# A change to a kernel

A Trainium2 kernel in Tile. Each change is traced through the code before it is run; then its result is given, and at the end why.

## The inputs

From the reference program:

~~~python
D_MODEL = 2048
BATCH = 1
SEQ = 256
DEPTH = 1
HEAD_DIM = 128
A_HEADS = 4
A_WIDTH = A_HEADS * HEAD_DIM
A_BLOCK = 256
A_TOPK = 3
A_QCHUNK = 32
RPE_BUCKETS = 32
RPE_MAX_DIST = 128
B_HEADS = 4
B_DK = 128
B_DV = 256
B_KWIDTH = B_HEADS * B_DK
B_VWIDTH = B_HEADS * B_DV
B_LOWRANK = 16
B_GATE_NORM = 16.0
B_CHUNK = 64
C_GROUPS = 4
C_GROUP_DIM = 128
C_WIDTH = C_GROUPS * C_GROUP_DIM
C_CHUNK = 128
N_BRANCH = 3
D_FF = 4 * D_MODEL
EPS = 1e-6
NEG_INF = -1e30
IN_WIDTHS = (A_WIDTH, A_WIDTH, A_WIDTH, B_KWIDTH, B_KWIDTH, B_VWIDTH, B_VWIDTH, B_LOWRANK, C_WIDTH, C_WIDTH, D_MODEL, D_MODEL, D_MODEL)
IN_WIDTH = sum(IN_WIDTHS)
kernel_name = "hybrid_moba_gla_gmlp_block"
_first_inputs = setup_inputs
_narrow_inputs = setup_inputs
~~~

The reference program's inputs, by name, type and shape:

~~~text
x: float32 [1, 256, 2048]
rpe_table: float32 [32, 4]
norm1_g: float32 [1, 2048]
w_in: float32 [1, 2048, 11792]
q_norm_g: float32 [1, 128]
k_norm_g: float32 [1, 128]
gla_lr_w: float32 [1, 16, 512]
gla_lr_b: float32 [1, 512]
gla_out_g: float32 [1, 256]
sg_ln_g: float32 [1, 512]
sg_ln_b: float32 [1, 512]
sg_w: float32 [1, 4, 128, 128]
sg_b: float32 [1, 4, 128]
w_br_a: float32 [1, 512, 2048]
w_br_b: float32 [1, 1024, 2048]
w_br_c: float32 [1, 512, 2048]
w_o: float32 [1, 2048, 2048]
norm2_g: float32 [1, 2048]
w_ff1: float32 [1, 2048, 8192]
w_ff2: float32 [1, 8192, 2048]
~~~

## The kernel

This version passes the check below.

~~~python
import math
from contextlib import ExitStack
import numpy as np
import concourse.bass as bass
import concourse.tile as tile
from concourse import mybir
from concourse._compat import with_exitstack
from concourse.masks import make_identity
F32 = mybir.dt.float32
F32R = mybir.dt.float32r
I32 = mybir.dt.int32
AF = mybir.ActivationFunctionType
ALU = mybir.AluOpType
AX = mybir.AxisListType
P = 128
T = 256
NT = 2
D = 2048
KT = D // P
HD = 128
NH = 4
DV = 256
CH = 64
LR = 16
FF = 4 * D
NB = 32
EPS = 1e-6
NEG = -1e30
GW = 512
KQ = 2
KL = 4
XC = 512
ORDERED = {mybir.EngineType.PE, mybir.EngineType.Activation, mybir.EngineType.DVE, mybir.EngineType.SP}
NT4 = 8
C_QA, C_KA, C_VA = 0, 512, 1024
C_QB, C_KB, C_VB, C_RB = 1536, 2048, 2560, 3584
C_LR = 4608
C_VC = 4624 + 512
C_GATE = 5648
PADS = (56, 24, 56)
ORDER = "P0 P1 P2 S3 P4 S5 S6 P7".split()
ORDER_O = "P0 P1 P6 P7 S2 P4 S3 P5".split()
ORDER_G = "P0 P1 S2 S3 P4 S5 S6 P7".split()
def seven_of(order):
    return [int(c[1]) for c in order if c[0] == "S"]
def rpe_onehot():
    n = np.arange(T - 1, -1, -1)
    exact = NB // 2
    nf = np.maximum(n, 1).astype(np.float32)
    large = exact + (np.log(nf / exact) / math.log(128 / exact) * (NB - exact)).astype(np.int32)
    b = np.where(n < exact, n, np.minimum(large, NB - 1))
    return (np.arange(NB)[:, None] == b[None, :]).astype(np.float32)
@with_exitstack
def trunk(ctx: ExitStack, tc: tile.TileContext, x, rpe_table, norm1_g, w_in, q_norm_g, k_norm_g,
          gla_lr_w, gla_lr_b, gla_out_g, sg_ln_g, sg_ln_b, sg_w, sg_b, w_br_a, w_br_b, w_br_c,
          w_o, norm2_g, w_ff1, w_ff2, onehot, out):
    nc = tc.nc
    mm = nc.tensor.matmul
    cpool = ctx.enter_context(tc.tile_pool(name="cpool", bufs=1))
    acts = ctx.enter_context(tc.tile_pool(name="acts", bufs=1))
    gpool = ctx.enter_context(tc.tile_pool(name="gpool", bufs=1))
    cpool.tile([P, PADS[0]], F32, name="pad0")
    gpool.tile([P, PADS[1]], F32, name="pad1")
    rpad = ctx.enter_context(tc.tile_pool(name="rpad", bufs=1, side="right"))
    rpad.tile([P, PADS[2]], F32, name="pad2")
    w_ctx = tc.tile_pool(name="wpool", bufs=3, side="right")
    wpool = w_ctx.__enter__()
    early_ctx = tc.tile_pool(name="early", bufs=1)
    early = early_ctx.__enter__()
    psum = ctx.enter_context(tc.tile_pool(name="psum", bufs=8, space=bass.MemoryType.PSUM))
    dpool = ctx.enter_context(tc.tile_pool(name="dpool", bufs=1, space=bass.MemoryType.DRAM))
    def bank(name):
        return psum.tile([P, 512], F32, tag="ps", name=name)
    V_N2, V_Q, V_K, V_SB = 0, KT, KT + 1, KT + 2
    NV = V_SB + NH
    rows1 = early.tile([KT, P], F32, name="rows1")
    h = cpool.tile([P, NT, D], F32, name="h")
    ident = cpool.tile([P, P], F32, name="ident")
    make_identity(nc, ident)
    rows2 = early.tile([NV, P], F32, name="rows2")
    nc.gpsimd.dma_start(rows2[V_N2:V_N2 + KT, :], norm2_g.rearrange("o (k p) -> (o k) p", p=P))
    nc.gpsimd.dma_start(rows2[V_Q:V_Q + 1, :], q_norm_g)
    nc.gpsimd.dma_start(rows2[V_K:V_K + 1, :], k_norm_g)
    nc.gpsimd.dma_start(rows2[V_SB:V_SB + NH, :], sg_b[0])
    rpe = early.tile([NB, NH], F32, name="rpe")
    nc.gpsimd.dma_start(rpe, rpe_table)
    oneh = early.tile([NB, T], F32, name="oneh")
    nc.gpsimd.dma_start(oneh, onehot)
    lrwb = early.tile([LR + 1, 512], F32, name="lrwb")
    nc.gpsimd.dma_start(lrwb[:LR, :], gla_lr_w[0])
    nc.gpsimd.dma_start(lrwb[LR:LR + 1, :], gla_lr_b)
    og = early.tile([P, DV], F32, name="og")
    nc.gpsimd.dma_start(og, gla_out_g.to_broadcast([P, DV]))
    lng = early.tile([P, 512], F32, name="lng")
    nc.gpsimd.dma_start(lng, sg_ln_g.to_broadcast([P, 512]))
    lnb = early.tile([P, 512], F32, name="lnb")
    nc.gpsimd.dma_start(lnb, sg_ln_b.to_broadcast([P, 512]))
    sgw = early.tile([P, NH, P], F32, name="sgw")
    nc.gpsimd.dma_start(sgw, sg_w[0].rearrange("g t s -> t g s"))
    def tri(name, op, pat, cm):
        t = early.tile([P, P], F32, name=name)
        nc.gpsimd.memset(t, 1.0)
        nc.gpsimd.affine_select(out=t, in_=t, compare_op=op, fill=0.0, base=0,
                                pattern=[[pat, P]], channel_multiplier=cm)
        return t
    upper = tri("upper", ALU.is_ge, 1, -1)
    cum = tri("cum", ALU.is_ge, 1, -1)
    nc.gpsimd.memset(cum[0:CH, CH:P], 0.0)
    rest = tri("rest", ALU.is_gt, -1, 1)
    nc.gpsimd.memset(rest[CH:P, 0:CH], 0.0)
    cum_r = early.tile([P, P], F32R, name="cum_r")
    nc.gpsimd.tensor_copy(cum_r, cum)
    rest_r = early.tile([P, P], F32R, name="rest_r")
    nc.gpsimd.tensor_copy(rest_r, rest)
    cind = early.tile([P, 2], F32, name="cind")
    nc.gpsimd.memset(cind, 0.0)
    nc.gpsimd.memset(cind[0:CH, 0:1], 1.0)
    nc.gpsimd.memset(cind[CH:P, 1:2], 1.0)
    def v3(t, a):
        return t.rearrange("p (a b) -> p a b", a=a)
    pending = []
    def later(fn=None):
        pending.append(fn)
    def step():
        if pending:
            fn = pending.pop(0)
            if fn is not None:
                fn()
    def drain():
        while pending:
            step()
    def rsqrt(dst, a, shape):
        s = early.tile(shape, F32, tag=f"rs_s{shape[1]}", name="rs_s", bufs=2)
        nc.scalar.activation(s, a, AF.Sqrt)
        nc.vector.reciprocal(dst, s)
        t = early.tile(shape, F32, tag=f"rs_t{shape[1]}", name="rs_t", bufs=2)
        nc.vector.tensor_mul(t, dst, dst)
        nc.vector.tensor_mul(t, t, a)
        nc.vector.tensor_scalar(t, t, -0.5, 1.5, op0=ALU.mult, op1=ALU.add)
        nc.vector.tensor_mul(dst, dst, t)
    def split_ps(dst, ps, scale=None):
        hi, lo = dst[..., 0:T], dst[..., T:2 * T]
        if scale is None:
            nc.scalar.activation(hi, ps, AF.Copy)
            nc.vector.tensor_tensor(lo, ps, hi.bitcast(F32), ALU.subtract)
        else:
            n = scale.shape[1]
            for j in range(n):
                nc.scalar.activation(hi[:, j, :], ps[:, j, :], AF.Copy, scale=scale[:, j:j + 1])
            for j in range(n):
                nc.vector.scalar_tensor_tensor(lo[:, j, :], ps[:, j, :], scale[:, j:j + 1], hi[:, j, :].bitcast(F32),
                                               op0=ALU.mult, op1=ALU.subtract)
    def fetch(src, r0, c0, w, parts=1, half=None):
        raw = wpool.tile([P, KL, GW], F32, tag="wraw", name="wraw", bufs=3)
        per = KL // parts
        for j in range(0, KL, per):
            rj = r0 + j * P
            if half is not None and 2 * j == KL:
                half()
            nc.sync.dma_start(raw[:, j:j + per, :w],
                              src[rj:rj + per * P, c0:c0 + w].rearrange("(k p) c -> p k c", p=P))
        return raw
    def split_w(raw, j0, w, parts=1):
        hi = wpool.tile([P, KQ, GW], F32R, tag="whi", name="whi", bufs=3)
        lo = wpool.tile([P, KQ, GW], F32R, tag="wlo", name="wlo", bufs=3)
        per = KQ // parts
        for j in range(0, KQ, per):
            src = raw[:, j0 + j:j0 + j + per, :w]
            nc.scalar.activation(hi[:, j:j + per, :w], src, AF.Copy)
            nc.vector.tensor_tensor(lo[:, j:j + per, :w], src, hi[:, j:j + per, :w].bitcast(F32), ALU.subtract)
        return hi, lo
    def weights(src, r0, nk, c0, w):
        for l in range(0, nk, KL):
            raw = fetch(src, r0 + l * P, c0, w)
            for j in range(0, KL, KQ):
                yield split_w(raw, j, w)
    def products(ps, act, k0, q, nk, hi, lo, w):
        for tt in range(NT):
            for j in range(KQ):
                k = q * KQ + j
                xh = act[:, k0 + k, tt * P:(tt + 1) * P]
                xl = act[:, k0 + k, T + tt * P:T + (tt + 1) * P]
                mm(ps[tt][:, :w], xh, hi[:, j, :w], start=(k == 0), stop=False)
                mm(ps[tt][:, :w], xh, lo[:, j, :w], start=False, stop=False)
                mm(ps[tt][:, :w], xl, hi[:, j, :w], start=False, stop=(k == nk - 1))
    def group_a(src, r0, nk, c0, w, act, k0=0):
        ps = [bank(f"ga{tt}") for tt in range(NT)]
        for q, (hi, lo) in enumerate(weights(src, r0, nk, c0, w)):
            products(ps, act, k0, q, nk, hi, lo, w)
            step()
        return ps
    def transpose4(ps, srcs):
        for i, s in enumerate(srcs):
            nc.tensor.transpose(ps[:, i * P:(i + 1) * P], s, ident)
    def columns(rows, n, name):
        ps = bank("cols")
        nc.tensor.transpose(ps[:, :n], rows, ident[:n, :n])
        t = cpool.tile([P, n], F32, name=name)
        nc.vector.tensor_copy(t, ps[:, :n])
        return t
    g1 = []
    xT = acts.tile([P, KT, 2 * T], F32R, tag="act0", name="xT")
    yT = acts.tile([P, KT, 2 * T], F32R, tag="act1", name="yT")
    def xt_pair(kp):
        ps = bank("xt")
        transpose4(ps, [h[:, tt, (2 * kp + j) * P:(2 * kp + j + 1) * P] for j in range(2) for tt in range(NT)])
        split_ps(xT[:, 2 * kp:2 * kp + 2, :], v3(ps, 2), g1[0][:, 2 * kp:2 * kp + 2])
    def load_x(c0, c1):
        nc.sync.dma_start(h[:, :, c0:c1], x[0, :, c0:c1].rearrange("(t p) c -> p t c", p=P))
    rb = early.tile([NB, NH, P], F32, name="rb")
    def first_group(c0):
        with tc.manual_schedule(engines=ORDERED):
            ps = [bank(f"ga{tt}") for tt in range(NT)]
            wts = {}
            warm = early.tile([P, 1], F32, name="warm")
            nc.vector.memset(warm, 1.0)
            nc.scalar.activation(warm, warm, AF.Sqrt)
            load_x(0, 256)
            nc.sync.dma_start(rows1, norm1_g.rearrange("o (k p) -> (o k) p", p=P))
            g1.append(columns(rows1, KT, "g1"))
            for q in range(KT // KQ + 1):
                if q < KT // KQ:
                    if q == 0:
                        raw = fetch(w_in[0], 0, c0, 512, parts=KL, half=lambda: load_x(256, 512))
                    elif q % 2 == 0:
                        load_x(q * 256, q * 256 + 512)
                        raw = fetch(w_in[0], q * KQ * P, c0, 512, parts=2)
                    xt_pair(q)
                    wts[q] = split_w(raw, q % 2 * KQ, 512, parts=KQ)
                    if q >= 4:
                        squares(q - 4)
                if q:
                    products(ps, xT, 0, q - 1, KT, *wts.pop(q - 1), 512)
            stats()
            cols = columns(rows2, NV, "cols")
            nc.vector.tensor_copy(rb, rpe.rearrange("b (h o) -> b h o", o=1).to_broadcast([NB, NH, P]))
        return ps, cols
    br_ctx = tc.tile_pool(name="br", bufs=1)
    br = br_ctx.__enter__()
    def t4(name):
        return br.tile([P, 1024], F32, tag="t4", name=name, bufs=NT4)
    def mask4(m):
        return m.bitcast(I32).rearrange("p (o t) -> p o t", o=1).to_broadcast([P, NH, P])
    r = gpool.tile([P, NT], F32, name="r")
    rq = early.tile([P, NT], F32, name="rq")
    rh = early.tile([P, NT], F32, name="rh")
    ssq = early.tile([P, NT, D // XC], F32, name="ssq")
    def squares(c):
        for tt in range(NT):
            junk = early.tile([P, XC], F32, tag="junk", name="junk")
            nc.scalar.activation(junk, h[:, tt, c * XC:(c + 1) * XC], AF.Square, accum_out=ssq[:, tt, c:c + 1])
    def stats():
        a = early.tile([P, NT], F32, name="st_a")
        nc.vector.tensor_reduce(out=a, in_=ssq, axis=AX.X, op=ALU.add)
        nc.vector.tensor_scalar(a, a, 1.0 / D, EPS, op0=ALU.mult, op1=ALU.add)
        rsqrt(r, a, [P, NT])
        nc.vector.tensor_scalar(rq, r, HD ** -0.5, None, op0=ALU.mult)
        nc.vector.tensor_mul(rh, r, r)
        nc.vector.tensor_scalar(rh, rh, 1.0 / HD, None, op0=ALU.mult)
    bias = [br.tile([P, NH, (tt + 1) * P], F32, name=f"bias{tt}") for tt in range(NT)]
    BW = 3 * P
    def bias_rows():
        bdram = dpool.tile([P, NH, BW], F32, name="bdram")
        for hp in range(2):
            ps = bank("pbias")
            for j in range(2):
                mm(ps[:, j * T:(j + 1) * T], rb[:, 2 * hp + j, :], oneh, start=True, stop=True)
            brow = v3(t4("brow")[:, :2 * BW], 2)
            nc.vector.memset(brow[:, :, T:], NEG)
            nc.vector.tensor_copy(brow[:, :, :T], v3(ps, 2))
            nc.gpsimd.dma_start(bdram[:, 2 * hp:2 * hp + 2, :], brow)
        for tt in range(NT):
            nc.gpsimd.dma_start(bias[tt], bass.AP(tensor=bdram.tensor, offset=bdram.offset + T - 1 - tt * P,
                                                  ap=[[NH * BW - 1, P], [BW, NH], [1, (tt + 1) * P]]))
    qk = {}
    def qk_norm(which, pqk, vg):
        sq, s8 = t4("sq"), early.tile([P, NT * NH], F32, tag="s8", name="s8", bufs=2)
        for tt in range(NT):
            nc.scalar.activation(sq[:, tt * 512:(tt + 1) * 512], pqk[tt], AF.Square)
        nc.vector.tensor_reduce(out=s8, in_=v3(sq, NT * NH), axis=AX.X, op=ALU.add)
        for tt in range(NT):
            sl = s8[:, tt * NH:(tt + 1) * NH]
            nc.vector.tensor_scalar(sl, sl, rh[:, tt:tt + 1], EPS, op0=ALU.mult, op1=ALU.add)
        r8 = early.tile([P, NT * NH], F32, tag="r8", name="r8", bufs=2)
        rsqrt(r8, s8, [P, NT * NH])
        qn = t4("qn")
        for tt in range(NT):
            sl = r8[:, tt * NH:(tt + 1) * NH]
            nc.vector.tensor_scalar(sl, sl, r[:, tt:tt + 1], None, op0=ALU.mult)
            nc.vector.tensor_tensor(v3(qn[:, tt * 512:(tt + 1) * 512], NH), v3(pqk[tt], NH),
                                    sl.rearrange("p (h o) -> p h o", o=1).to_broadcast([P, NH, HD]), ALU.mult)
        qk[which] = dst = v3(t4(which), NH)
        def turn(tt):
            ps = bank("qkt")
            transpose4(ps, [qn[:, (tt * NH + hh) * P:(tt * NH + hh + 1) * P] for hh in range(NH)])
            nc.scalar.activation(dst[:, :, tt * P:(tt + 1) * P], v3(ps, NH), AF.Copy, scale=cols[:, vg:vg + 1])
        later()
        later(lambda: turn(0))
        later(lambda: turn(1))
    sc, pT = {}, {}
    def scores(qi):
        n = (qi + 1) * P
        sc[qi] = s = br.tile([P, NH, n], F32, name=f"sc{qi}") if qi == 0 else v3(t4("sc1"), NH)
        per = 512 // n
        for b in range(NH // per):
            ps = bank("psc")
            for j in range(per):
                hh = b * per + j
                mm(ps[:, j * n:(j + 1) * n], qk["qT"][:, hh, qi * P:(qi + 1) * P], qk["kT"][:, hh, 0:n],
                   start=True, stop=True)
            nc.vector.scalar_tensor_tensor(s[:, b * per:(b + 1) * per, :], v3(ps, per), HD ** -0.5,
                                           bias[qi][:, b * per:(b + 1) * per, :], op0=ALU.mult, op1=ALU.add)
        nm = early.tile([P, NH], F32, tag="nm", name="nm", bufs=2)
        nc.vector.tensor_reduce(out=nm, in_=s, axis=AX.X, op=ALU.max, negate=True)
        sm = early.tile([P, NH], F32, tag="sm", name="sm", bufs=2)
        for hh in range(NH):
            nc.scalar.activation(s[:, hh, :], s[:, hh, :], AF.Exp, bias=nm[:, hh:hh + 1], accum_out=sm[:, hh:hh + 1])
        nc.vector.reciprocal(sm, sm)
        for hh in range(NH):
            nc.vector.tensor_scalar(s[:, hh, :], s[:, hh, :], sm[:, hh:hh + 1], None, op0=ALU.mult)
    def probs_t(qi, si):
        if si not in pT:
            pT[si] = v3(t4("pT0"), NH) if si == 0 else br.tile([P, NH, P], F32, name="pT1")
        ps = bank("ppt")
        transpose4(ps, [sc[qi][:, hh, si * P:(si + 1) * P] for hh in range(NH)])
        t0 = (qi - si) * P
        nc.scalar.activation(pT[si][:, :, t0:t0 + P], v3(ps, NH), AF.Copy)
    def attend(hp, va):
        ps = bank("pya")
        for j in range(2):
            hh = 2 * hp + j
            o = ps[:, j * T:(j + 1) * T]
            mm(o, va[:, 0, hh * P:(hh + 1) * P], pT[0][:, hh, :], start=True, stop=False, skip_group_check=True)
            mm(o[:, P:T], va[:, 1, hh * P:(hh + 1) * P], pT[1][:, hh, :], start=False, stop=True,
               skip_group_check=True)
        split_ps(yT[:, 2 * hp:2 * hp + 2, :], v3(ps, 2))
    pqa, cols = first_group(C_QA)
    qk_norm("qT", pqa, V_Q)
    pka = group_a(w_in[0], 0, KT, C_KA, 512, xT)
    qk_norm("kT", pka, V_K)
    later(bias_rows)
    pva = group_a(w_in[0], 0, KT, C_VA, 512, xT)
    va = v3(t4("va"), NT)
    for tt in range(NT):
        nc.scalar.activation(va[:, tt, :], pva[tt], AF.Copy, scale=r[:, tt:tt + 1])
    lrs = early.tile([P, NT, LR], F32, name="lrs")
    lrT = early.tile([LR + 1, T], F32, name="lrT")
    nc.vector.memset(lrT, 1.0)
    dec = early.tile([P, NT, NH, 2], F32, name="dec")
    G16 = 1.0 / 16.0
    dk = {}
    def lr_turn():
        ps = bank("lrt")
        for tt in range(NT):
            nc.tensor.transpose(ps[:LR, tt * P:(tt + 1) * P], lrs[:, tt, :], ident)
        nc.vector.tensor_copy(lrT[:LR, :], ps[:LR, :T])
    def log_sig():
        dk["la"] = la = v3(t4("la"), NT)
        pz = [bank("pz") for tt in range(NT)]
        sp = v3(t4("sp"), NT)
        for tt in range(NT):
            mm(pz[tt], lrT[:, tt * P:(tt + 1) * P], lrwb, start=True, stop=True)
        for tt in range(NT):
            nc.scalar.activation(sp[:, tt, :], pz[tt], AF.Abs)
        nc.scalar.activation(sp, sp, AF.Exp, scale=-1.0)
        nc.scalar.activation(sp, sp, AF.Ln, bias=1.0)
        for tt in range(NT):
            nc.vector.scalar_tensor_tensor(la[:, tt, :], pz[tt], 0.0, sp[:, tt, :], op0=ALU.min, op1=ALU.subtract)
        for e in ("lah", "lal"):
            dk[e] = br.tile([P, NT, 512], F32R, tag="t4r", name=e, bufs=2)
        nc.scalar.activation(dk["lah"], la, AF.Copy)
        nc.vector.tensor_tensor(dk["lal"], la, dk["lah"].bitcast(F32), ALU.subtract)
        for e in ("e1", "e2", "e3"):
            dk[e] = v3(t4(e), NT)
    def decays(tt):
        la = dk["la"][:, tt, :]
        pb, pr = bank("pb"), bank("pr")
        for ps, tri_r in ((pb, cum_r), (pr, rest_r)):
            mm(ps, tri_r, dk["lah"][:, tt, :], start=True, stop=False)
            mm(ps, tri_r, dk["lal"][:, tt, :], start=False, stop=True)
        pd = bank("pd")
        for hh in range(NH):
            mm(pd[:, 2 * hh:2 * hh + 2], la[:, hh * P:(hh + 1) * P], cind, start=True, stop=True)
        nc.scalar.activation(dk["e1"][:, tt, :], pb, AF.Exp, scale=G16)
        nc.scalar.activation(dk["e2"][:, tt, :], pb, AF.Exp, scale=-G16)
        nc.scalar.activation(dk["e3"][:, tt, :], pr, AF.Exp, scale=G16)
        nc.scalar.activation(dec[:, tt, :, :].rearrange("p h c -> p (h c)"), pd[:, :2 * NH], AF.Exp, scale=G16)
    wT = early.tile([P, NH, P], F32, name="wT")
    nc.gpsimd.memset(wT, 0.0)
    def w_turn():
        ps = bank("pwt")
        transpose4(ps, [sgw[:, g, :] for g in range(NH)])
        nc.vector.copy_predicated(wT, mask4(upper), v3(ps, NH))
    def mix(tt):
        ps = bank("pmx")
        for g in range(NH):
            mm(ps[:, g * P:(g + 1) * P], wT[:, g, :], v[:, tt, g * P:(g + 1) * P], start=True, stop=True)
        for g in range(NH):
            nc.vector.scalar_tensor_tensor(u[:, tt, g * P:(g + 1) * P], ps[:, g * P:(g + 1) * P],
                                           cols[:, V_SB + g:V_SB + g + 1], u[:, tt, g * P:(g + 1) * P],
                                           op0=ALU.add, op1=ALU.mult)
    def mix_turn(gp):
        ps = bank("pyc")
        transpose4(ps, [u[:, tt, (2 * gp + j) * P:(2 * gp + j + 1) * P] for j in range(2) for tt in range(NT)])
        k = 3 * NH + 2 * gp
        split_ps(yT[:, k:k + 2, :], v3(ps, 2))
    later(lambda: scores(0))
    later(lambda: scores(1))
    u, v = v3(t4("u"), NT), v3(t4("v"), NT)
    cuts = (0, 348, 694, 2 * 512 + LR)
    ends = (0, LR, LR + 512, 2 * 512 + LR)
    for c0, c1 in zip(cuts, cuts[1:]):
        pc = group_a(w_in[0], 0, KT, C_LR + c0, c1 - c0, xT)
        for i in range(3):
            a, b = max(c0, ends[i]), min(c1, ends[i + 1])
            if a >= b:
                continue
            for tt in range(NT):
                src = pc[tt][:, a - c0:b - c0]
                if i == 0:
                    nc.vector.tensor_scalar(lrs[:, tt, a:b], src, r[:, tt:tt + 1], None, op0=ALU.mult)
                else:
                    nc.scalar.activation((u, v)[i - 1][:, tt, a - ends[i]:b - ends[i]], src, AF.Gelu_apprx_tanh,
                                         scale=r[:, tt:tt + 1])
        if c0 == 0:
            later(lambda: probs_t(0, 0))
            later(lr_turn)
            later(lambda: probs_t(1, 0))
            later(lambda: probs_t(1, 1))
            later(log_sig)
            later(w_turn)
        elif c1 < cuts[-1]:
            later(lambda: attend(0, va))
            later(lambda: decays(0))
            later(lambda: attend(1, va))
            later(lambda: decays(1))
    mv = early.tile([P, NT, 2], F32, name="mv")
    for tt in range(NT):
        bs = early.tile([P, 6], F32, tag="bs", name="bs", bufs=2)
        nc.vector.bn_stats(bs, v[:, tt, :])
        nc.vector.bn_aggr(mv[:, tt, :], bs)
    va2 = early.tile([P, NT], F32, name="va2")
    nc.vector.tensor_scalar(va2, mv[:, :, 1], EPS, None, op0=ALU.add)
    vr = early.tile([P, NT], F32, name="vr")
    rsqrt(vr, va2, [P, NT])
    for tt in range(NT):
        vt = v[:, tt, :]
        nc.vector.tensor_scalar(vt, vt, mv[:, tt, 0:1], vr[:, tt:tt + 1], op0=ALU.subtract, op1=ALU.mult)
        nc.vector.tensor_mul(vt, vt, lng)
        nc.vector.tensor_add(vt, vt, lnb)
    for _ in range(3):
        later()
    for tt in range(NT):
        later(lambda tt=tt: mix(tt))
    later()
    for gp in range(2):
        later(lambda gp=gp: mix_turn(gp))
    pq = group_a(w_in[0], 0, KT, C_QB, 512, xT)
    qd, ki, ke = dk["e1"], dk["e2"], dk["e3"]
    for tt in range(NT):
        nc.vector.scalar_tensor_tensor(qd[:, tt, :], pq[tt], rq[:, tt:tt + 1], qd[:, tt, :], op0=ALU.mult, op1=ALU.mult)
    qdT, kiT = v3(t4("qdT"), NH), v3(t4("kiT"), NH)
    def qd_turn(src, dst, tt):
        ps = bank("qkt")
        transpose4(ps, [src[:, tt, hh * P:(hh + 1) * P] for hh in range(NH)])
        nc.scalar.activation(dst[:, :, tt * P:(tt + 1) * P], v3(ps, NH), AF.Copy)
    later(lambda: qd_turn(qd, qdT, 0))
    later(lambda: qd_turn(qd, qdT, 1))
    pk = group_a(w_in[0], 0, KT, C_KB, 512, xT)
    for tt in range(NT):
        nc.vector.scalar_tensor_tensor(ki[:, tt, :], pk[tt], r[:, tt:tt + 1], ki[:, tt, :], op0=ALU.mult, op1=ALU.mult)
        nc.vector.scalar_tensor_tensor(ke[:, tt, :], pk[tt], r[:, tt:tt + 1], ke[:, tt, :], op0=ALU.mult, op1=ALU.mult)
    later(lambda: qd_turn(ki, kiT, 0))
    later(lambda: qd_turn(ki, kiT, 1))
    amt = t4("am")
    nc.gpsimd.memset(amt, 0.0)
    def intra(tt):
        ps = bank("pam")
        for hh in range(NH):
            mm(ps[:, hh * P:(hh + 1) * P], kiT[:, hh, tt * P:(tt + 1) * P], qdT[:, hh, tt * P:(tt + 1) * P],
               start=True, stop=True)
        nc.vector.copy_predicated(v3(amt[:, tt * 512:(tt + 1) * 512], NH), mask4(cum), v3(ps, NH))
    later(lambda: intra(0))
    later(lambda: intra(1))
    am = amt.rearrange("p (n h t) -> p n h t", n=NT, h=NH)
    vb, ob, gate, st = {}, {}, {}, {}
    def states(hp, c):
        if c == 0:
            st[hp, 0] = v3(t4("st01"), 2)
            st[hp, 2] = br.tile([P, 512], F32, tag="st2", name="st2", bufs=2)
        dst = st[hp, 2] if c == 2 else st[hp, 0][:, c, :]
        tt, r0 = c // 2, (c % 2) * CH
        ps = bank("pst")
        for j in range(2):
            hh = 2 * hp + j
            mm(ps[:, j * DV:(j + 1) * DV], ke[r0:r0 + CH, tt, hh * P:(hh + 1) * P],
               vb[hp][r0:r0 + CH, tt, j * DV:(j + 1) * DV], start=True, stop=True)
        if c == 0:
            nc.vector.tensor_copy(dst, ps)
        else:
            for j in range(2):
                nc.vector.scalar_tensor_tensor(dst[:, j * DV:(j + 1) * DV], st[hp, 0][:, c - 1, j * DV:(j + 1) * DV],
                                               dec[:, tt, 2 * hp + j, c % 2:c % 2 + 1], ps[:, j * DV:(j + 1) * DV],
                                               op0=ALU.mult, op1=ALU.add)
    osq = early.tile([P, 2, NT, 2], F32, name="osq")
    def outputs(hp, tt):
        if tt == 0:
            ob[hp] = v3(t4("ob"), NT)
        ps = bank("po")
        for j in range(2):
            hh = 2 * hp + j
            o = ps[:, j * DV:(j + 1) * DV]
            mm(o, am[:, tt, hh, :], vb[hp][:, tt, j * DV:(j + 1) * DV], start=True, stop=False, skip_group_check=True)
            for cc in range(2):
                c = 2 * tt + cc
                if c:
                    s = st[hp, 2] if c == 3 else st[hp, 0][:, c - 1, :]
                    mm(o[cc * CH:(cc + 1) * CH, :], qdT[:, hh, c * CH:(c + 1) * CH], s[:, j * DV:(j + 1) * DV],
                       start=False, stop=True, skip_group_check=True)
        nc.scalar.activation(ob[hp][:, tt, :], ps, AF.Copy)
        for j in range(2):
            junk = early.tile([P, XC], F32, tag="junk", name="junk")
            nc.scalar.activation(junk[:, :DV], ob[hp][:, tt, j * DV:(j + 1) * DV], AF.Square,
                                 accum_out=osq[:, hp, tt, j:j + 1])
    def out_norm(hp):
        o4 = osq[:, hp].rearrange("p t j -> p (t j)")
        nc.vector.tensor_scalar(o4, o4, 1.0 / DV, EPS, op0=ALU.mult, op1=ALU.add)
        r4 = early.tile([P, 2 * NT], F32, tag="r4", name="r4", bufs=2)
        rsqrt(r4, o4, [P, 2 * NT])
        for tt in range(NT):
            for j in range(2):
                o = ob[hp][:, tt, j * DV:(j + 1) * DV]
                nc.vector.scalar_tensor_tensor(o, o, r4[:, 2 * tt + j:2 * tt + j + 1],
                                               gate[hp][:, tt, j * DV:(j + 1) * DV], op0=ALU.mult, op1=ALU.mult)
    def out_turn(hp, i):
        ps = bank("ybt")
        transpose4(ps, [ob[hp][:, tt, (2 * i + j) * P:(2 * i + j + 1) * P] for j in range(2) for tt in range(NT)])
        k = NH + 4 * hp + 2 * i
        split_ps(yT[:, k:k + 2, :], v3(ps, 2))
    for hp in range(2):
        pvb = group_a(w_in[0], 0, KT, C_VB + hp * 512, 512, xT)
        vb[hp] = v3(t4("vb"), NT)
        for tt in range(NT):
            nc.scalar.activation(vb[hp][:, tt, :], pvb[tt], AF.Copy, scale=r[:, tt:tt + 1])
        for c in range(3):
            later(lambda hp=hp, c=c: states(hp, c))
        later()
        for tt in range(NT):
            later(lambda hp=hp, tt=tt: outputs(hp, tt))
        prb = group_a(w_in[0], 0, KT, C_RB + hp * 512, 512, xT)
        gate[hp] = v3(t4("gate"), NT)
        for tt in range(NT):
            gv = gate[hp][:, tt, :]
            nc.scalar.activation(gv, prb[tt], AF.Sigmoid, scale=r[:, tt:tt + 1])
            nc.vector.scalar_tensor_tensor(gv, prb[tt], r[:, tt:tt + 1], gv, op0=ALU.mult, op1=ALU.mult)
            for j in range(2):
                nc.vector.tensor_mul(gv[:, j * DV:(j + 1) * DV], gv[:, j * DV:(j + 1) * DV], og)
        later(lambda hp=hp: out_norm(hp))
        later()
        for i in range(2):
            later(lambda hp=hp, i=i: out_turn(hp, i))
    pg = [group_a(w_in[0], 0, KT, C_GATE, 512, xT)]
    drain()
    br_ctx.__exit__(None, None, None)
    early_ctx.__exit__(None, None, None)
    ffp = ctx.enter_context(tc.tile_pool(name="ffp", bufs=1, reuse_waits="tile"))
    hsq = gpool.tile([P, NT, 4], F32, name="hsq")
    r2 = gpool.tile([P, NT], F32, name="r2")
    hs = gpool.tile([P, NT], F32, name="hs")
    def kinds_of(pairs, tag, bufs, per):
        out = {}
        for i in range(0, len(pairs), per):
            t = ffp.tile([P, per, 2, 4, P], F32R, tag=tag, name="kinds", bufs=bufs)
            out.update({kp: t[:, j] for j, kp in enumerate(pairs[i:i + per])})
        return out
    def block_sums(a, s):
        b = a.rearrange("p j (t c) -> p (j t) c", c=P)
        nc.vector.tensor_sub(b[:, 3], b[:, 1], b[:, 3])
        nc.vector.tensor_sub(b[:, 1], b[:, 0], b[:, 1])
        nc.vector.tensor_sub(b[:, 0], b[:, 3], b[:, 0])
        nc.vector.tensor_add(b[:, 2], b[:, 2], b[:, 0])
        def split():
            nc.scalar.activation(s[:, 0], b, AF.Copy)
            nc.vector.tensor_tensor(s[:, 1], b, s[:, 0].bitcast(F32), ALU.subtract)
        return split
    def both(fns):
        def go():
            rest = [r for r in [f() for f in fns] if r]
            return both(rest) if rest else None
        return go if fns else None
    def turn_into(dst, ks, srcs, gain=None, kinds={}, fn=AF.Copy):
        banks, halves, rest = [], [], []
        for s in srcs:
            banks.append(bank("tt"))
            transpose4(banks[-1], s)
        for k, ps in zip(ks, banks):
            a = ffp.tile([P, 2, T], F32, tag="half", name="half", bufs=3)
            halves.append(a)
            if gain is None:
                nc.scalar.activation(a, v3(ps, 2), fn)
            else:
                for j in range(2):
                    nc.scalar.activation(a[:, j, :], v3(ps, 2)[:, j, :], fn, scale=gain[:, k + j:k + j + 1])
        for k, a in zip(ks, halves):
            if dst is not None:
                split_ps(dst[:, k:k + 2, :], a)
            if k // 2 in kinds:
                rest.append(lambda a=a, s=kinds[k // 2]: block_sums(a, s))
        return both(rest)
    W2 = 2 * GW
    class Group:
        def __init__(self, src, r0, c0, act, sums, order, first, last, k0=0):
            self.src, self.r0, self.c0, self.act, self.sums, self.order = src, r0, c0, act, sums, order
            self.k0 = k0
            self.first, self.last = first, last
            self.banks, self.done = {}, {}
            z = sum(c[0] == "S" for c in order)
            p = len(order) - z
            self.total = dict(c11=6 * p + 3 * z, c12=6 * p + 3 * z, c21=6 * p + 3 * z, c22=6 * p,
                              P1=3 * z, P5=3 * z, P6=3 * z, P7=3 * z)
        def three(self, role, ah, al, wh, wl):
            if role not in self.banks:
                self.banks[role], self.done[role] = bank(role), 0
            for a, w in ((ah, wh), (ah, wl), (al, wh)):
                n = self.done[role]
                mm(self.banks[role], a, w, start=(n == 0), stop=(n == self.total[role] - 1))
                self.done[role] = n + 1
    def block(g, kp, tt, j):
        k, a = g.k0 + 2 * kp + j, made[g.act] if isinstance(g.act, str) else g.act
        return a[:, k, tt * P:(tt + 1) * P], a[:, k, T + tt * P:T + (tt + 1) * P]
    def kind(g, kp, i):
        return g.sums[kp][:, 0, i, :], g.sums[kp][:, 1, i, :]
    def fetch2(g, kp):
        raw = ffp.tile([P, 2, W2], F32, tag="fraw", name="fraw", bufs=3)
        nc.sync.dma_start(raw, g.src[g.r0 + 2 * kp * P:g.r0 + (2 * kp + 2) * P, g.c0:g.c0 + W2]
                          .rearrange("(k p) c -> p k c", p=P))
        return raw.rearrange("p k (c w) -> p (k c) w", c=2)
    slot = [0]
    def parts():
        i = slot[0] = (slot[0] + 1) % 3
        return (hlp.tile([P, 4, GW], F32R, tag=f"fhi{i}", name="fhi"),
                hlp.tile([P, 4, GW], F32R, tag=f"flo{i}", name="flo"))
    def split2(hi, lo, a, b, src, step=4):
        for i in range(a, b, step):
            e = min(b, i + step)
            nc.scalar.activation(hi[:, i:e], src[:, i - a:e - a], AF.Copy)
            nc.vector.tensor_tensor(lo[:, i:e], src[:, i - a:e - a], hi[:, i:e].bitcast(F32), ALU.subtract)
    def weight_sums(q, raws):
        raw = raws[q]
        ts = ffp.tile([P, 4, GW], F32, tag="fsum", name="fsum")
        raws[q] = raw, ts
        nc.vector.tensor_tensor(ts[:, 0:2], raw[:, 1:3], raw[:, 0:1].to_broadcast([P, 2, GW]), ALU.add)
        nc.vector.tensor_add(ts[:, 2], ts[:, 0], raw[:, 2])
        nc.vector.tensor_add(ts[:, 3], ts[:, 2], raw[:, 3])
    def prep(piece, raws):
        g, what, kp, q = piece
        raw = raws[q]
        hi, lo = parts()
        if what == "P":
            split2(hi, lo, 0, 4, raw, 2 if q == 0 else 4)
        elif what == "A":
            split2(hi, lo, 0, 3, raw[0][:, 1:4])
        else:
            raw, ts = raws.pop(q)
            split2(hi, lo, 0, 4, ts, 2)
        return hi, lo
    def multiply(piece, w, half=None):
        g, what, kp, q = piece
        hi, lo = w
        if what == "P":
            for tt in range(NT):
                for j in range(2):
                    for c in range(2):
                        g.three(f"c{tt + 1}{2 - c}", *block(g, kp, tt, j), hi[:, 2 * j + c], lo[:, 2 * j + c])
                if tt == 0 and half is not None:
                    half()
        else:
            if what == "A":
                todo = (("P1", block(g, kp, 0, 0)), ("c12", kind(g, kp, 2)), ("c11", block(g, kp, 0, 1)))
            else:
                todo = (("P5", kind(g, kp, 3)), ("P7", kind(g, kp, 1)), ("P6", kind(g, kp, 0)),
                        ("c21", block(g, kp, 1, 1)))
            for i, (role, a) in enumerate(todo):
                g.three(role, *a, hi[:, i], lo[:, i])
    def new_u():
        return ffp.tile([P, 4, GW], F32, tag="fu", name="fu", bufs=3)
    def seven(g):
        b = g.banks
        u = new_u()
        nc.scalar.activation(u[:, 1], b["P1"], AF.Copy)
        nc.vector.tensor_add(u[:, 0], u[:, 1], b["P6"])
        nc.vector.tensor_add(u[:, 3], u[:, 0], b["P7"])
        nc.vector.tensor_sub(u[:, 0], b["P5"], u[:, 0])
        nc.vector.tensor_sub(u[:, 2], b["P5"], u[:, 3])
        return u
    def turns(dst, n, c, src, gain, kinds, fn):
        return turn_into(dst, [n * 8 + c * 4 + 2 * jp for jp in range(2)],
                  [[src(tt, (c * 4 + 2 * jp + j) * P) for j in range(2) for tt in range(NT)] for jp in range(2)],
                  gain, kinds, fn)
    def residual(n):
        def into(tt, c, src):
            hv = h[:, tt, n * W2 + c * GW:n * W2 + (c + 1) * GW]
            nc.vector.tensor_add(hv, src, hv)
        def first(g):
            u = seven(g)
            for tt, c in ((0, 1), (1, 1), (0, 0), (1, 0)):
                into(tt, c, u[:, 2 * tt + c])
        def squares_of(c):
            for tt in range(NT):
                u = ffp.tile([P, 2, T], F32, tag="half", name="half", bufs=3).rearrange("p j t -> p (j t)")
                hv = h[:, tt, n * W2 + c * GW:n * W2 + (c + 1) * GW]
                nc.scalar.activation(u, hv, AF.Square, accum_out=hsq[:, tt, 2 * n + c:2 * n + c + 1])
        def last(g):
            for c in (1, 0):
                for tt in range(NT):
                    into(tt, c, g.banks[f"c{tt + 1}{2 - c}"])
            def src(tt, c0):
                return h[:, tt, n * W2 + c0:n * W2 + c0 + P]
            def norm():
                squares_of(1)
                squares_of(0)
                if n:
                    nc.vector.tensor_reduce(out=hs, in_=hsq, axis=AX.X, op=ALU.add)
                    nc.vector.tensor_scalar(hs, hs, 1.0 / D, EPS, op0=ALU.mult, op1=ALU.add)
                    return root
                return None
            def root():
                nc.scalar.activation(r2, hs, AF.Sqrt)
                nc.vector.reciprocal(r2, r2)
                t = gpool.tile([P, NT], F32, name="rt")
                nc.vector.tensor_mul(t, r2, r2)
                nc.vector.tensor_mul(t, t, hs)
                nc.vector.tensor_scalar(t, t, -0.5, 1.5, op0=ALU.mult, op1=ALU.add)
                nc.vector.tensor_mul(r2, r2, t)
            return [None, lambda: turns(made["hT"], n, 1, src, n2c, hS, AF.Copy),
                    lambda: turns(made["hT"], n, 0, src, n2c, hS, AF.Copy), norm]
        return first, last
    def square_in(ph, n):
        def first(g):
            g.u = seven(g)
        def last(g):
            b, u = g.banks, g.u
            if not fS:
                fS.update(kinds_of(seven_of(ORDER), "xs", 1, 4))
                made["fT"] = acts.tile([P, KT, 2 * T], F32R, tag="act1", name="fT")
            for i, name in ((1, "c11"), (3, "c21"), (0, "c12"), (2, "c22")):
                nc.vector.tensor_add(u[:, i], u[:, i], b[name])
            def relu(c):
                for tt in range(NT):
                    nc.scalar.activation(u[:, 2 * tt + c], u[:, 2 * tt + c], AF.Relu,
                                         scale=r2[:, tt:tt + 1])
            def src(tt, c0):
                return u[:, 2 * tt + c0 // GW, c0 % GW:c0 % GW + P]
            return [lambda: (relu(1), relu(0)) and None, lambda: turns(made["fT"], n, 1, src, None, fS, AF.Square),
                    lambda: turns(made["fT"], n, 0, src, None, fS, AF.Square)]
        return first, last
    def add_in(ph, n):
        ends = ph == FF // D - 1
        def into(tt, c, src):
            hv = h[:, tt, n * W2 + c * GW:n * W2 + (c + 1) * GW]
            nc.vector.tensor_add(hv, src, hv)
            return hv
        def first(g):
            g.u = u = seven(g)
            if ends:
                for tt, c in ((0, 1), (1, 1), (0, 0), (1, 0)):
                    into(tt, c, u[:, 2 * tt + c])
        def last(g):
            for tt in range(NT):
                for c in range(2):
                    hv = into(tt, c, g.banks[f"c{tt + 1}{2 - c}"])
                    if ends:
                        c0 = n * W2 + c * GW
                        nc.sync.dma_start(out[0, tt * P:(tt + 1) * P, c0:c0 + GW], hv)
            if not ends:
                nc.gpsimd.dma_start(h[:, :, n * W2:(n + 1) * W2], g.u.rearrange("p (t c) w -> p t (c w)", t=NT),
                                    accum_op=ALU.add)
            return []
        return first, last
    def gate_in(i, hf):
        def first(g):
            g.u = seven(g)
        def last(g):
            b, u = g.banks, g.u
            gates[i, hf] = u
            for j, name in ((1, "c11"), (3, "c21"), (0, "c12"), (2, "c22")):
                nc.vector.tensor_add(u[:, j], u[:, j], b[name])
            def sigmoid():
                for tt in range(NT):
                    v = u[:, 2 * tt:2 * tt + 2]
                    nc.scalar.activation(v, v, AF.Sigmoid, scale=r[:, tt:tt + 1])
            if (i, hf) == (2, 1):
                mS.update(kinds_of(seven_of(ORDER_O), "xs", 1, 4))
                return [sigmoid, lambda: merged_turn(0, 1, gates[0, 0])]
            return [sigmoid]
        return first, last
    def merged_turn(n, c, m):
        def src(tt, c0):
            return m[:, 2 * tt + c0 // GW, c0 % GW:c0 % GW + P]
        return turns(mT, n, c, src, None, mS, AF.Copy)
    def branch_in(i, hf):
        def last(g):
            u = gates[i, hf]
            for tt in range(NT):
                for c in (1, 0):
                    v = u[:, 2 * tt + c]
                    nc.vector.tensor_mul(v, g.banks[f"c{tt + 1}{2 - c}"], v)
            if i:
                m = gates[0, hf]
                nc.vector.tensor_add(m, m, u)
            if (i, hf) == (2, 1):
                hS.update(kinds_of(seven_of(ORDER), "fu", 3, 2))
                made["hT"] = acts.tile([P, KT, 2 * T], F32R, tag="act0", name="hT")
                return [None, lambda: merged_turn(1, 1, m), lambda: merged_turn(1, 0, m)]
            if (i, hf) == (1, 1):
                return [None, lambda: merged_turn(0, 0, gates[0, 0])]
            return []
        return lambda g: None, last
    gates, mS, hS, fS = {}, {}, {}, {}
    n2c = cols[:, V_N2:V_N2 + KT]
    mT = yT
    made = {}
    xS = kinds_of(seven_of(ORDER_G), "xs", 1, 4)
    groups = []
    for hf in range(2):
        for i, (wsrc, k0, nk) in enumerate(((w_br_a, 0, 4), (w_br_b, 4, 8), (w_br_c, 12, 4))):
            if (i, hf) != (0, 0):
                groups.append(Group(w_in[0], 0, C_GATE + i * D + hf * W2, xT, xS, ORDER_G, *gate_in(i, hf)))
            groups.append(Group(wsrc[0], 0, hf * W2, yT, {}, [f"P{j}" for j in range(nk // 2)], *branch_in(i, hf), k0))
    for n in range(2):
        groups.append(Group(w_o[0], 0, n * W2, mT, mS, ORDER_O, *residual(n)))
    for ph in range(FF // D):
        for n in range(2):
            groups.append(Group(w_ff1[0], 0, ph * D + n * W2, "hT", hS, ORDER, *square_in(ph, n)))
        for n in range(2):
            groups.append(Group(w_ff2[0], ph * D, n * W2, "fT", fS, ORDER, *add_in(ph, n)))
    pieces, quads = [], []
    for g in groups:
        for c in g.order:
            kp = int(c[1])
            pieces += [(g, w, kp, len(quads)) for w in ("P" if c[0] == "P" else "AB")]
            quads.append((g, kp))
    raws, wts, after = {}, {}, []
    LEAD = 2
    def ready(i):
        if i < len(pieces):
            q = pieces[i][3]
            while len(fetched) < min(q + 3, len(quads)):
                raws[len(fetched)] = fetch2(*quads[len(fetched)])
                fetched.append(1)
            wts[i] = prep(pieces[i], raws)
            if i + 1 < len(pieces) and pieces[i + 1][1] == "A":
                weight_sums(pieces[i + 1][3], raws)
    def xs_turn(kp):
        srcs = [h[:, tt, (2 * kp + j) * P:(2 * kp + j + 1) * P] for j in range(2) for tt in range(NT)]
        return turn_into(None, [2 * kp], [srcs], g1[0], xS)
    todo = {}
    def run(i, when):
        for fn in todo.pop((i, when), ()):
            rest = fn and fn()
            if rest:
                todo.setdefault((i + 1, "early"), []).insert(0, rest)
    fetched = []
    with tc.manual_schedule(engines=ORDERED):
        u = gates[0, 0] = new_u()
        def first_sigmoid(c):
            for tt in range(NT):
                nc.scalar.activation(u[:, 2 * tt + c], pg[c][tt], AF.Sigmoid, scale=r[:, tt:tt + 1])
        first_sigmoid(0)
        ps = [bank(f"ga{tt}") for tt in range(NT)]
        pg.append(ps)
        src, ahead, rest = weights(w_in[0], 0, KT, C_GATE + 512, 512), [], []
        ahead.append(next(src))
        ahead.append(next(src))
        pairs = seven_of(ORDER_G)
        for q in range(KT // KQ):
            if q + 2 < KT // KQ:
                ahead.append(next(src))
            rest = [r for r in [f() for f in rest] if r]
            products(ps, xT, 0, q, KT, *ahead.pop(0), 512)
            if pairs:
                rest.append(xs_turn(pairs.pop(0)))
        w_ctx.__exit__(None, None, None)
        hlp = ctx.enter_context(tc.tile_pool(name="hlp", bufs=1, side="right", reuse_waits="tile"))
        for i in range(LEAD):
            ready(i)
        first_sigmoid(1)
        for i, piece in enumerate(pieces):
            g = piece[0]
            ends = i + 1 == len(pieces) or pieces[i + 1][0] is not g
            if ends:
                g.first(g)
            ready(i + LEAD)
            run(i, "early")
            multiply(piece, wts.pop(i), half=lambda: run(i, "half"))
            run(i, "half")
            run(i, "late")
            if ends:
                for (d, when), fn in zip(((1, "early"), (1, "late"), (2, "half"), (3, "early")), g.last(g)):
                    todo.setdefault((i + d, when), []).append(fn)
_INS = ['x', 'rpe_table', 'norm1_g', 'w_in', 'q_norm_g', 'k_norm_g', 'gla_lr_w', 'gla_lr_b', 'gla_out_g',
        'sg_ln_g', 'sg_ln_b', 'sg_w', 'sg_b', 'w_br_a', 'w_br_b', 'w_br_c', 'w_o', 'norm2_g', 'w_ff1', 'w_ff2']
def kernel(**inputs):
    import concourse.bacc as _bacc
    from concourse.bass_utils import run_bass_kernel_spmd as _run
    nc = _bacc.Bacc("TRN2", target_bir_lowering=False, num_devices=1)
    arrays, args = {}, []
    for name in _INS + ['onehot']:
        a = rpe_onehot() if name == 'onehot' else np.ascontiguousarray(inputs[name])
        arrays[f"in_{name}_dram"] = a
        args.append(nc.dram_tensor(f"in_{name}_dram", a.shape, mybir.dt.from_np(a.dtype), kind="ExternalInput").ap())
    args.append(nc.dram_tensor("out_0_dram", (1, T, D), F32, kind="ExternalOutput").ap())
    with tile.TileContext(nc) as tc:
        trunk(tc, *args)
    r = _run(nc, [arrays], core_ids=[0])
    return r.results[0]["out_0_dram"]
~~~

## The check

Each version is built for the chip and then run in the instruction-level simulator with its race detector on. The run must end, and the outputs must be finite and agree with the reference within bounds. A version can fail by a data race, a semaphore race, a deadlock, NaN or inf, wrong values, a read of memory that it has not written, or a refusal by the build. The simulator fills memory that was never written with NaN and refuses most reads of bytes that still belong to an earlier tile. Tile gives a tile its slot at its first write; tiles of one tag take their slots in the order in which the code first writes them, while other ready work may be reordered; a deadlock over slots is found when the kernel is built. The race detector takes semaphore waits and drains, with what follows from them, as order. Queue order serves between TensorE's matmuls and transposes, except in the row-tile case below; on another engine it does not order a compute instruction's write after an earlier compute instruction's read, whatever the distance. It also counts as data races, when nothing orders them, two engines on one PSUM bank and 32-partition quadrant, reads included; two matmuls from different row tiles of one tiling mode into one bank and quadrant; and two Pool instructions in which different Q7 cores both read or both write the same 16 partitions, the cores being counted from each operand's start partition. A wait on an engine's compute instruction covers its earlier compute instructions. Most reads of SBUF or PSUM bytes last written under another tensor's name are refused, padding included.

## Change 1, to the kernel above

~~~diff
--- before.py
+++ after.py
@@ -39,6 +39,7 @@
 C_GATE = 5648
 PADS = (56, 24, 56)
 ORDER = "P0 P1 P2 S3 P4 S5 S6 P7".split()
+ORDER_F2 = "P0 P2 S1 S3 P4 S5 S6 P7".split()
 ORDER_O = "P0 P1 P6 P7 S2 P4 S3 P5".split()
 ORDER_G = "P0 P1 S2 S3 P4 S5 S6 P7".split()
 def seven_of(order):
@@ -741,7 +742,7 @@
         def last(g):
             b, u = g.banks, g.u
             if not fS:
-                fS.update(kinds_of(seven_of(ORDER), "xs", 1, 4))
+                fS.update(kinds_of(seven_of(ORDER_F2), "xs", 1, 4))
                 made["fT"] = acts.tile([P, KT, 2 * T], F32R, tag="act1", name="fT")
             for i, name in ((1, "c11"), (3, "c21"), (0, "c12"), (2, "c22")):
                 nc.vector.tensor_add(u[:, i], u[:, i], b[name])
@@ -755,7 +756,8 @@
                     lambda: turns(made["fT"], n, 0, src, None, fS, AF.Square)]
         return first, last
     def add_in(ph, n):
-        ends = ph == FF // D - 1
+        out_now = ph == FF // D - 1
+        ends = out_now and n == 1
         def into(tt, c, src):
             hv = h[:, tt, n * W2 + c * GW:n * W2 + (c + 1) * GW]
             nc.vector.tensor_add(hv, src, hv)
@@ -775,6 +777,9 @@
             if not ends:
                 nc.gpsimd.dma_start(h[:, :, n * W2:(n + 1) * W2], g.u.rearrange("p (t c) w -> p t (c w)", t=NT),
                                     accum_op=ALU.add)
+                if out_now:
+                    nc.gpsimd.dma_start(out[0, :, n * W2:(n + 1) * W2].rearrange("(t p) c -> p t c", p=P),
+                                        h[:, :, n * W2:(n + 1) * W2])
             return []
         return first, last
     def gate_in(i, hf):
@@ -833,7 +838,7 @@
         for n in range(2):
             groups.append(Group(w_ff1[0], 0, ph * D + n * W2, "hT", hS, ORDER, *square_in(ph, n)))
         for n in range(2):
-            groups.append(Group(w_ff2[0], ph * D, n * W2, "fT", fS, ORDER, *add_in(ph, n)))
+            groups.append(Group(w_ff2[0], ph * D, n * W2, "fT", fS, ORDER_F2, *add_in(ph, n)))
     pieces, quads = [], []
     for g in groups:
         for c in g.order:
~~~

### Trace

1. The hunks in order.
   - Constants: `ORDER_F2 = "P0 P2 S1 S3 P4 S5 S6 P7"` is added, with four S pairs (1, 3, 5, 6) against three in `ORDER`.
   - `square_in`: `fS` is built from `ORDER_F2`, on tag `xs`, one buffer, `per`=4.
   - `add_in` flags: `out_now` marks phase 3, and `ends` holds only for phase 3 with n=1.
   - `add_in.last`: for phase 3, n=0 a Pool-queue DMA sends `h[:, :, 0:1024]` to `out`.
   - Groups: both ff2 groups of every phase run in `ORDER_F2`.

2. Coverage and counts. `ORDER_F2` names pairs 0 to 7 once each. With z=4, p=4 the totals are c11=c12=c21=24+12=36, c22=24 and P1=P5=P6=P7=12. A P piece gives each c bank 2·3=6 matmuls, four times 24. An A piece gives P1, c12 and c11 three each; a B piece gives P5, P7, P6 and c21 three each. Every `start` and `stop` falls on its first and last matmul.

3. Does the fourth sum overflow the `xs` tile? `kinds_of` allocates `[P, per, 2, 4, P]` whatever the list length, so `per`=4 already had room, and indices 0..3 now go to pairs 1, 3, 5, 6. Tile size is unchanged. `if not fS` still allocates once, after the w_o groups that read `mS` have been emitted.

4. Who writes sum 1 before its reader? Pair 1 is k=2,3, hence n=0, c=0, jp=1. ff1 n=0 ends at piece e. Its c=0 turn runs at e+2 "half", `block_sums` at e+3 early, and the split at e+4 early, all inside ff1 n=1. The first reader, S1 A of ff2, comes after that whole group. Pairs 5 and 6 come from ff1 n=1, ending at f: pair 6 turns at f+1 late and is split at f+3 early; pair 5 turns at f+2 half, is summed at f+3 and split at f+4. Now f+1=P0, f+2=P2, f+3/f+4=S1, f+5/f+6=S3, f+7=P4, f+8=S5 A. P0, P2, S1 and S3 need only k from 0 to 7, all from n=0. Everything arrives first. In phases 1 to 3 the rewrite of sum 1 follows the earlier ff2 matmuls, a dependency Tile tracks.

5. Can the `half` tag, three buffers, lock up because pair 1 now keeps its tile longer? In the n=0 turns, pairs 2 and 3 take two tiles; pair 2's is finished by `split_ps`. Pairs 0 and 1 take the third buffer and pair 2's. Pairs 3 and 1 are held, but the next `half` request comes a whole group later, after e+4. Reuse before that is as it was.

6. PSUM has eight slots. At f+1, P0 takes four slots released by `seven` (P1, P5, P6, P7). The two turns take two `tt` banks each, freed by the copies emitted beside them; the old c banks are freed by the adds in `last`. S1 A at f+3 opens one bank and S1 B three, giving 4+4=8. The opening is one piece earlier than in `ORDER`, yet the last `tt` copies were issued at f+2, before it. No cycle forms.

7. Weight pipeline. `ready` on P2 calls `weight_sums` for S1, and on S1 B for S3, after S1 B has read the single `fsum` tile. `fraw` is fetched up to q+2, where the old tile's readers were already issued. The three `fhi`/`flo` slots rotate as earlier, piece i+2 replacing i-1.

8. Phase 3, n=0. `first` skips the early add, since `ends` is false. `last` adds the four c banks into h, then the accumulate DMA adds `g.u`: u is counted once. For n=1, `first` adds u, `last` adds the banks and each quarter goes out. Could the new store read h before the accumulate lands? The Trainium skill's DMA page says two DMAs through one queue are not ordered and a completion wait is required. Both touch the same tile `h`; Tile records the accumulate's write and the store's read and generates that semaphore wait. The existing `bdram` write and `bias` read rely on the same DMA-to-DMA dependency.

9. Shapes and rules. `out[0, :, 0:1024]` becomes [128, 2, 1024], matching h. Both sides are F32, so no cast; accumulation stays on the Pool queue as that page requires. n=1 touches columns 1024..2047, disjoint in h and `out`; together they cover 2048. The one `fu` slot left by `hS` makes n=1's `seven` wait for the accumulate reading u, which depends only on earlier work.

10. Arithmetic is the same identity on one pair more per ff2 group, with hi/lo splits as in the four-sum `ORDER_G`; rounding grows little. The riskiest access is the new store of h after the accumulate, closed by the tracked dependency on `h`. A pass is forecast.

Verdict before the run: it passes the check (chance of passing: 88 in 100).

### Result

The version passed the check. It also gave the right result on a Trainium2 chip.

## Why change 1 passed

A near version deadlocked:

~~~text
DeadlockException: Deadlock detected!
Tile half_5924 (needed by I-5925, InstActivation from kernel.py::601) is waiting for a slot of tag 'half' (without tag= or offset=, a tile's tag is its name) of pool 'ffp' (bufs=3); all of that tag's slots are held by half_5878, half_5880, half_5922.
Tile fraw_5996 (needed by I-5997, InstDMACopy from kernel.py::636) is waiting for a slot of tag 'fraw' (without tag= or offset=, a tile's tag is its name) of pool 'ffp' (bufs=3); all of that tag's slots are held by fraw_5826, fraw_5886, fraw_5976.
If the tiles on a line above must be live at the same time, raise bufs= for their tag or give some of them another tag.
[cut]
~~~

From that version to this one:

~~~diff
--- before.py
+++ after.py
@@ -40,5 +40,5 @@
 PADS = (56, 24, 56)
 ORDER = "P0 P1 P2 S3 P4 S5 S6 P7".split()
-ORDER_F2 = "P0 P1 S2 S3 P4 S5 S6 P7".split()
+ORDER_F2 = "P0 P2 S1 S3 P4 S5 S6 P7".split()
 ORDER_O = "P0 P1 P6 P7 S2 P4 S3 P5".split()
 ORDER_G = "P0 P1 S2 S3 P4 S5 S6 P7".split()
~~~

The tightest place is the `half` tag, `bufs=3`. For n=0 the c=1 turn fills tiles for pairs 2 and 3 at e+1 "late", and the c=0 turn asks for pairs 0 and 1 at e+2 "half". A pair listed in `fS` holds its tile until `split` at its second "early" step, e+3 for the c=1 turn. An unlisted pair's tile is finished by `split_ps` inside `turn_into`.

`ORDER_F2 = "P0 P2 S1 S3 P4 S5 S6 P7"` puts one S pair in each turn. At e+2 only pair 3 is held, so two slots serve pairs 0 and 1. For n=1 the held pair is 6, leaving two for 4 and 5.

The near version's S2 and S3 share the c=1 turn. Two tiles stay held, pair 0 takes the third, and pair 1's copy waits. `turn_into` issues both copies before any `split_ps`, and the splits of 2 and 3 come later still, while `tc.manual_schedule(engines=ORDERED)` keeps that order. In the message `half_5878`, `half_5880` are likely pairs 2 and 3, `half_5922` pair 0 and `half_5924` pair 1; the `fraw` wait is likely a consequence. The rule follows from the code and the message.

The trace in hindsight. The forecast was right. Step 5 decided it: pair 2's tile is freed by `split_ps`, so pairs 0 and 1 get "the third buffer and pair 2's"; that is the point on which the near version fails.

Step 9 is false in "The one `fu` slot left by `hS` makes n=1's `seven` wait". `hS` fills two of three `fu` slots, but its last readers are the ff1 n=1 matmuls of phase 3, so in the phase 3 ff2 groups those two slots can come free and n=1 need not wait.

The counts in steps 2, 4 and 6 (36, 24 and 12 matmuls, splits at e+4, f+3 and f+4, eight banks) recount correctly. The pass settles step 8's doubt about the store after the accumulate for the simulator, and the chip run gave the right result.

To carry over. When a change moves which items of a rotating tag are kept for later work, count the tiles still held at each next request in the fixed issue order. Two long-held tiles from one turn plus two new requests do not fit three slots.
